# A change to a kernel

A Trainium2 kernel in raw Bass for eight cores. Each change is traced through the code before it is run; then its result is given, and at the end why.

## The inputs

From the reference program:

~~~python
D_MODEL = 1024
BATCH = 1
SEQ = 1024
DEPTH = 2
DEC_BATCH = 8
DEC_SEQ = 4
PAST_LEN = 2048
PAGE_SIZE = 128
D_MIX = D_MODEL
D_A = D_MIX // 2
HEAD_A = 64
N_HEADS_A = D_A // HEAD_A
LORA_W = 64
LORA_A = 64
LORA_G = 128
D_A_PROJ = 3 * D_A + LORA_W + LORA_A + LORA_G
SPLITS_A = (D_A, 2 * D_A, 3 * D_A, 3 * D_A + LORA_W, 3 * D_A + LORA_W + LORA_A)
D_B = D_MIX - D_A
S5_GROUP = 16
N_GROUPS_B = D_B // S5_GROUP
S5_STATE = 64
D_IN_AB = D_A_PROJ + D_B
HEAD_C = 128
HALF_C = HEAD_C // 2
N_HEADS_C = D_MIX // HEAD_C
SCALE_C = HALF_C ** -0.5
Q_BLOCK = 128
D_FF = 4 * D_MODEL
RMS_EPS = 1e-6
GN_EPS = 64e-5
DECAY_SCALE = math.exp(-0.5)
LAMBDA_INIT = 0.8 - 0.6 * math.exp(-0.3 * 1)
NEG_INF = -1e30
F32 = jnp.float32
kernel_name = 'hybrid_rwkv7_s5_diffattn_decoder_step'
~~~

The reference program's inputs, by name, type and shape, before any split over the cores:

~~~text
x_prompt: float32 [1, 1024, 1024]
x_sample: float32 [8, 4, 1024]
state_shift: float32 [8, 1792]
state_wkv: float32 [8, 8, 64, 64]
state_ssm_re: float32 [8, 32, 64]
state_ssm_im: float32 [8, 32, 64]
cache_k: float32 [160, 128, 8, 128]
cache_v: float32 [160, 128, 8, 128]
page_table: int32 [8, 16]
c_prompt: float32 [1, 1024]
c_sample: float32 [8, 1024]
norm_mix: float32 [2, 1024]
norm_mlp: float32 [2, 1024]
norm_f: float32 [1024]
w_ada: float32 [2, 1024, 6144]
b_ada: float32 [2, 6144]
w_out: float32 [2, 1024, 1024]
w_up: float32 [2, 1024, 4096]
w_down: float32 [2, 4096, 1024]
w_in_ab: float32 [1024, 2304]
rwkv_mu: float32 [1792]
rwkv_w0: float32 [512]
rwkv_w_up: float32 [64, 512]
rwkv_a0: float32 [512]
rwkv_a_up: float32 [64, 512]
rwkv_g_up: float32 [128, 512]
rwkv_k_k: float32 [512]
rwkv_k_a: float32 [512]
rwkv_r_k: float32 [8, 64]
rwkv_lnx_w: float32 [512]
rwkv_lnx_b: float32 [512]
s5_lam_re: float32 [32, 64]
s5_lam_im: float32 [32, 64]
s5_log_dt: float32 [32]
s5_b_re: float32 [32, 64, 16]
s5_b_im: float32 [32, 64, 16]
s5_c_re: float32 [32, 16, 64]
s5_c_im: float32 [32, 16, 64]
s5_d: float32 [32, 16]
s5_w_glu: float32 [512, 512]
s5_b_glu: float32 [512]
diff_w_qkv: float32 [1024, 3072]
diff_lq1: float32 [64]
diff_lk1: float32 [64]
diff_lq2: float32 [64]
diff_lk2: float32 [64]
diff_subln: float32 [128]
~~~

## The kernel

This version passes the check below. Parts that the changes do not touch are left out, as marked.

~~~python
import math
from contextlib import ExitStack
import numpy as np
import concourse.bass as bass
from concourse import mybir
F32 = mybir.dt.float32
I32 = mybir.dt.int32
F32R = mybir.dt.float32r
ALU = mybir.AluOpType
ACT = mybir.ActivationFunctionType
AX = mybir.AxisListType
P = 128
# ... lines 13 to 15 left out
TP, NB, TS = 1024, 1, 4
# ... lines 17 to 25 left out
N_PAIR = 4
# ... lines 27 to 52 left out
N_ADA, ADA_FIRST = 48, 8
ADA_PAIR, ADA_S5_FIRST, ADA_S5_LAST = 6, 5, 3
ADA_S5 = range(N_ADA - ADA_S5_FIRST - ADA_S5_LAST, N_ADA)
AT_IN = ADA_FIRST
AT_U = AT_IN + 1 + 2 * N_PAIR + ADA_S5[0] - ADA_FIRST
# ... lines 58 to 67 left out
def ada_batch(j):
    first = ADA_FIRST + j * ADA_PAIR
    return range(first, first + ADA_PAIR if j < N_PAIR - 1 else ADA_S5[0])
def pair_order():
    yield from (("rk", 0), ("v", 0))
    for j in range(N_PAIR):
        if j + 1 < N_PAIR:
            yield from (("rk", j + 1), ("v", j + 1))
        yield from (("ada", n) for n in ada_batch(j))
# ... lines 77 to 79 left out
def at_ada(n):
    if n in ADA_S5:
        return AT_ADA_S5 + n - ADA_S5[0]
    return n if n < ADA_FIRST else AT["ada", n]
# ... lines 84 to 94 left out
    before = [i for i in range(n) if slot_of(i) == slot_of(n)]
    last = before[-1] if before else None
    if n >= SPLIT_END and last < AT_OUT[0]:
        last = SPLIT_END - 1
    return last
def weight_stream(w):
# ... lines 101 to 113 left out
    ada = dense(w["w_ada"][0], 0, 0, 24) + dense(w["w_ada"][1], 0, 0, 24)
    items = ada[:ADA_FIRST] + dense(w_in, 0, 1536, 1)
    for kind, n in pair_order():
        items.append({"rk": [(w_in, n * P, P), (w_in, 512 + n * P, P)], "v": [(w_in, 1024 + n * P, P)]}.get(kind) or ada[n])
    items += dense(w_in, 0, 1792, 2) + [ada[n] for n in ADA_S5] + [[(w["s5_w_glu"], 0, 512)]]
# ... lines 119 to 123 left out
KIND = {step: kind for kind, steps in {
# ... lines 125 to 131 left out
    "post": "mean_sum centered qo_sq var_sum var_read gn_std gate_sum mix_tile",
    "few": "few_sums few_lc few_exp few_clamped few_norm few_ready few_turned few_copied few_grams few_masked few_d2 few_d2_copied "
           "few_d4 few_f few_xy few_xy_copied few_zq few_zq_copied few_du few_du_copied few_state few_square few_var few_var_read few_std "
           "few_gate few_mixed few_out few_out_copied",
    "chunk": "tm_turned tm_ready grams f_first gram_masked d2 d2_copied d2_copied_t d4 d4_copied d4_copied_t d8 d8_added "
             "d8_copied f4p f_level level_p1 level_copied_t q_copied "
             "level_copied level_p2 rhs_ready xy xy_copied zq zt_first zt_ready q_first rw_free o_read "
             "states_turned states_copied",
    "state": "state state_new",
    "s5": "shift_turned shout_ready u_done u_copied s5_turned crow_turned crow_copied ut_turned ut_copied toeplitz by_used etx_turned rotated tm_made us_turned us_saved ut_zero "
          "etx_copied ety_turned ety_copied left h_states y_done gelu_done y_turned y_copied s5_states_turned "
          "sfin_rows d_rows dt_exp angles s5_funcs powers input_powers glu_sig glu_used",
    "attend": "v_done v_copied qs_saved k_turned scores scores_free row_max probs pt_turned pt_copied o_done "
              "o_copied",
    "sample": "qpad_zero qpad s_new page_turned page_copied page_scored page_used s_max s_exp s_coef pts_done "
              "pts_copied os_ready os_copied os_turned os_done o_sq o_std o_normed",
    "own": "x_own h_own k_own v_own q_own own_done own_free own_squares own_summed own_std own_x own_h own_hidden own_relu",
}.items() for step in steps.split()}
class Ledger:
    def __init__(self, nc, ctx, known):
        self.nc, self.ctx, self.known = nc, ctx, known
        self.sems, self.count, self.at = {}, {}, {}
    def sem(self, name):
        if name not in self.sems:
            self.sems[name] = self.ctx.enter_context(self.nc.semaphore(name))
        return self.sems[name]
    def sig(self, engine, *steps, by=1):
        name = f"{engine}_{KIND.get(steps[0][0], steps[0][0])}"
        self.count[name] = self.count.get(name, 0) + by
        for step in steps:
            self.at[step] = (name, self.count[name])
        return self.sem(name), by
    def when(self, *step):
        if self.known is None:
            return self.sem("first_build"), 1
        name, value = self.known[step]
        return self.sem(name), value
    def own(self, engine, step):
        name = f"{engine}_{KIND.get(step[0], step[0])}"
        return self.sem(name), self.count[name]
class Region:
    def __init__(self, buf, size):
        self.buf, self.size, self.at = buf, size, 0
    def take(self, *shape, parts=P):
        n = int(np.prod(shape))
        assert self.at + n <= self.size, (self.at, n, self.size)
        ap = self.buf[0:parts, self.at:self.at + n]
        self.at += n
        if len(shape) == 1:
            return ap
        names = " ".join(f"d{i}" for i in range(len(shape)))
        return ap.rearrange(f"p ({names}) -> p {names}", **{f"d{i}": s for i, s in enumerate(shape)})
def mid(ap, n):
    return ap.unsqueeze(1).to_broadcast([ap.shape[0], n, ap.shape[1]])
def rep(ap, n):
    return ap.unsqueeze(len(ap.shape)).to_broadcast(list(ap.shape) + [n])
def smp(ap):
    return ap[:, TP:T].rearrange("p (b q) -> p b q", q=TS)
S5_ROWS = ("LOGDT", "LI", "DT", "AR", "AI", "MAG8", "FR", "FI", "C1", "S1", "A4R", "A4I", "P8C", "P8S", "LR", "DC",
           "TH", "W1", "W2", "W3", "W4")
U64, UI64, U16, NUI64, L16, L32, L64 = range(7)
U4, UI4, U4B, NUI4, L4 = range(5)
U_HALF = L8 + 1
U_UNITS = 2 * U_HALF
N_TILE, N_STAGE, TILE_LAG = TP // P, 13, 7
N_ALL = N_PAIR * N_TILE
N_POST = 6
S_TM, S_D2, S_D4, S_D8, S_F, S_L1, S_L2, S_M1, S_M2, S_XY, S_ZQ, S_C0, S_C1 = range(N_STAGE)
N16 = N_PAIR * TS
SAMPLE_FIRST, SAMPLE_STEPS = (N_PAIR - 1) * TILE_LAG * N_TILE + 2, 27
def slots():
    for s in range(-TILE_LAG, TILE_LAG * (N_ALL - 1) + N_STAGE + N_POST):
        n, i = divmod(s, TILE_LAG)
        old = (n - 1, i + TILE_LAG) if 0 < n <= N_ALL and i + TILE_LAG < N_STAGE else None
        new = (n, i) if 0 <= n < N_ALL else None
        prep = (n + 1, i) if n + 1 < N_ALL else None
        g, t = divmod(s - N_STAGE, TILE_LAG)
        post = (g, t) if 0 <= g < N_ALL and t < N_POST else None
        step = s - SAMPLE_FIRST if 0 <= s - SAMPLE_FIRST < SAMPLE_STEPS else None
        yield s, old, new, prep, post, step
def fill_plan():
    plan, period = {}, TILE_LAG * N_TILE
    for j in range(N_PAIR - 1):
        first, last = (period * j if j else -TILE_LAG), period * (j + 1) - TILE_LAG
        steps = [("z", j + 1, *divmod(i, KT)) for i in range(3 * len(CHUNKS) * KT)]
        for s in range(first, last):
            plan[s] = steps[len(steps) * (s - first) // (last - first):len(steps) * (s + 1 - first) // (last - first)]
        for s, n in enumerate(ada_batch(j), last):
            plan.setdefault(s, []).append(("ada", n, 0, 0))
            plan.setdefault(s + 1, []).append(("turn", n, 0, 0))
    for i, n in enumerate(ada_batch(N_PAIR - 1)):
        s = period * (N_PAIR - 1) + 3 * i + 1
        plan.setdefault(s, []).append(("ada", n, 0, 0))
        plan.setdefault(s + 1, []).append(("turn", n, 0, 0))
    return plan
def fill_banks():
    bank, before, last, u = {}, {}, {6: None, 7: None}, 0
    for s in sorted(PLAN):
        for kind, x, n, k in PLAN[s]:
            unit = ("z", x, n) if kind == "z" else ("ada", x)
            if unit in bank:
                continue
            b = 6 if kind == "ada" and x in ada_batch(N_PAIR - 1) else 6 + u % 2
            bank[unit], before[unit], last[b], u = b, last[b], unit, u + 1
    return bank, before, last
PLAN = fill_plan()
BANK, BEFORE, LAST_ON = fill_banks()
def unit_free(unit):
    if unit is None:
        return ("mod_biased", ADA_FIRST - 1)
    return ("z_copied", unit[1], unit[2]) if unit[0] == "z" else ("mod_biased", unit[1])
def place(g):
    j, k = divmod(g, N_TILE)
    return j, k, slice(k * P, k * P + P)
def sets_before_scan():
    yield from (("z", 0), ("z", 1), ("z", 2), ("lw", 0), ("la", 0), ("z", 3), ("lw", 1), ("la", 1), ("z", 4))
    for j in range(2, N_PAIR):
        yield from (("lw", j), ("la", j))
class Memory:
    def __init__(self, nc, ctx):
        def sb(name, shape, dt=F32):
            return ctx.enter_context(nc.sbuf_tensor(name, shape, dt))
        def tiles(buf):
            return buf[:, 0:KT * T].rearrange("p (k t) -> p k t", t=T)
        BIG, RING, WORK = KT * T, 8192, 16432
        address = {}
        def buffer(name, size):
            address[name] = (nc.sbuf_base + 31) // 32 * 32
            return sb(name, [P, size])[:, :]
        def rounded(name, buf, first, size):
            return nc.alloc_sbuf_tensor_at(name, [P, size], F32R, offset=address[buf] + 4 * first)[:, :]
        self.xbuf, self.hbuf, self.mbuf = (buffer(n, BIG) for n in ("x_buffer", "h_buffer", "mix_buffer"))
        self.xT, self.hT, self.mT = tiles(self.xbuf), tiles(self.hbuf), tiles(self.mbuf)
        self.ring = buffer("weight_ring", RING).rearrange("p (s c) -> p s c", s=4)
        work = self.work = buffer("work", WORK)
        self.hhi, self.hlo = tiles(rounded("h_hi", "h_buffer", 0, BIG)), tiles(rounded("h_lo", "work", 0, BIG))
        self.mhi, self.mlo = (rounded(n, "mix_buffer", i * 4 * T, 4 * T).rearrange("p (k t) -> p k t", t=T)
                              for i, n in enumerate(("hidden_hi", "hidden_lo")))
        self.whi, self.wlo = ([rounded(f"w_{n}{s}", buf, first + i * 2048, 2048)
                               for s, (buf, first) in enumerate((("work", 12336), ("weight_ring", 4096)))]
                              for i, n in enumerate(("hi", "lo")))
        self.ident, self.mean1, self.bd1 = (sb(n, [P, P]) for n in ("ident", "mean1", "bd1"))
        self.msk = sb("msk", [P, 7, P])
        self.eye = self.msk[:, 0, C64:P]
        self.msk4 = sb("msk4", [N16, 5, N16])
        self.vecT = sb("vecT", [P, P])
        self.bT = sb("bT", [P, 96])
        self.modT = sb("modT", [P, 2, 48, ND])
        self.gain = sb("gain", [P, 2, 2, KT, ND])
        self.condT = sb("condT", [P, KT, 32])
        self.pick = sb("strip_pick", [P, ND])
        self.shiftT = sb("shiftT", [P, ZT, NB])
        self.lastz = sb("lastz", [P, ZT, ND])
        self.edge = sb("chunk_edges", [P, 2, 2])
        self.modrow = sb("modulation_rows", [P, 256])[:, :]
        self.keep = sb("one_minus_mu", [P, ZT])
        self.xo = sb("x_own", [P, KT, TO])[:, :, :]
        self.core = sb("core_sb", [P, 1 + CORES])
        self.pidx = sb("partition_index", [P, 1])
        self.pt = sb("page_table_sb", [P, N_PAGES], I32)
        self.rowidx = sb("page_rows", [P, N_PAGES], I32)
        self.lam = sb("lam", [P, 8])
        self.eps = sb("eps", [P, 4])
        self.banks = ctx.enter_context(nc.psum_tensor("banks", [P, 8, 512], F32))
        self.spill = nc.dram_tensor("x_spill", (P, KT * T), F32, kind="Internal").ap()
        h = self.hbuf
        self.vrows = h[:, 7100:7228]
        self.brows, self.crows, self.csig = h[0:96, 0:P], h[0:ND, 1024:2048], h[0:ND, 6000:7024]
        self.srows = h[0:NB, 2048:2048 + ZT * P]
        self.lrows = h[0:1, 4096:4352]
        norm = work[:, BIG:BIG + 4 * T]
        self.sq = norm[:, 0:2 * T].rearrange("p (i t) -> p i t", i=2)
        self.rstd = norm[:, 2 * T:3 * T]
        self.hid = self.ssq = norm[:, 3 * T:4 * T]
        r = Region(work, WORK)
        self.lorw = r.take(2, 512)
        self.Z = r.take(2, 3, T)
# ... lines 309 to 311 left out
        self.S, self.S1 = r.take(C64), r.take(C64)
# ... lines 313 to 319 left out
        self.LWA = self.xbuf.rearrange("p (i j t) -> p i j t", i=2, j=N_PAIR)
# ... lines 321 to 324 left out
        self.SF = r.take(N_PAIR, C64)
        self.fewZ, self.few_row = r.take(N_PAIR, 3, TS), r.take(N16)
        self.few_lc, self.few_e2, self.few_sq, self.few_rk, self.few_rn, self.few_kn, self.few_bon, self.few_qo, self.few_rv = (
            r.take(N16) for _ in range(9))
        self.few_e1 = r.take(N_PAIR, TS + 1)
# ... lines 330 to 346 left out
        self.fewKB = r.take(2, N_PAIR, P, parts=N16)
        self.fewRHS, self.fewXY = r.take(2, 2, C64, parts=N16), r.take(2, 2, C64, parts=N16)
        self.few_s, self.few_s1, self.few_tt = (r.take(N_PAIR, C64) for _ in range(3))
# ... lines 350 to 444 left out
def sync_program(nc, block, led, m, a, o):
    sig, when = led.sig, led.when
    @block.sync
    def _(sp):
        stream = weight_stream(a)
        def weights(first, last):
            for n in range(first, last):
# ... lines 452 to 476 left out
def gpsimd_program(nc, block, led, m, a, o):
    sig, when = led.sig, led.when
    @block.gpsimd
    def _(pool):
# ... lines 481 to 524 left out
        for _, _, _, prep, post, step in slots():
# ... lines 526 to 528 left out
            if post and post[1] == 3:
                pool.wait_ge(*when("var_read", post[0]))
                inverse_root(m.RV, ("gn_std", post[0]))
# ... lines 532 to 603 left out
def tensor_program(nc, block, led, m):
    sig, when = led.sig, led.when
    banks = m.banks
    @block.tensor
    def _(pe):
# ... lines 609 to 625 left out
        def split_tile(n, lhs_hi, lhs_lo, rhs_hi, rhs_lo, kts, ready=None, used=None):
# ... lines 627 to 630 left out
            for k in range(kts):
                if ready is not None:
                    pe.wait_ge(*when(*ready[k]))
                for w, h, first, end in ((lhs_hi, rhs_hi, True, False), (lhs_hi, rhs_lo, False, False),
                                         (lhs_lo, rhs_hi, False, True)):
                    for c, (t0, t1) in enumerate(CHUNKS):
                        last = mm(banks[:, 3 * (i % 2) + c, 0:t1 - t0], w(k), h(k)[:, t0:t1],
                                  first and k == 0, end and k == kts - 1)
            last.then_inc(*sig("pe", ("set_done", i), *([("split_used", used)] if used is not None else [])))
        def first_split_item(n, src_hi, src_lo, ready):
# ... lines 641 to 646 left out
            for k in range(KT):
                pe.wait_ge(*when(*ready[k]))
                for t in range(2):
                    ts = slice(t * P, t * P + P)
                    for w, h, first, end in ((hi, src_hi, True, False), (hi, src_lo, False, False), (lo, src_hi, False, True)):
                        for c, (t0, t1) in enumerate(CHUNKS):
                            last = mm(banks[:, 3 * ((i + t) % 2) + c, 0:t1 - t0], w[:, k, ts], h[:, k, t0:t1],
                                      first and k == 0, end and k == KT - 1)
# ... lines 655 to 704 left out
        def modulation(first, last):
            for n in range(first, last + 1):
                if n == first and n:
                    pe.wait_ge(*when("mod_biased", n - 1))
                elif n >= first + 2:
                    pe.wait_ge(*when("mod_biased" if n >= first + 3 else "mod_copied", n - 3 if n >= first + 3 else n - 2))
# ... lines 711 to 713 left out
                if n > first:
# ... lines 715 to 729 left out
        def fill(steps):
            for kind, x, n, k in steps:
                unit = ("z", x, n) if kind == "z" else ("ada", x)
                bank = BANK[unit]
                if kind == "turn":
                    strip_turn(x, bank)
                elif kind == "ada":
# ... lines 737 to 749 left out
        def ada(batch):
# ... lines 751 to 775 left out
        for s, old, new, prep, post, step in slots():
# ... lines 777 to 779 left out
            tensor_rwkv_around(pe, led, m, mm, s % TILE_LAG, prep, post)
# ... lines 781 to 784 left out
        for j in range(N_PAIR):
# ... lines 786 to 818 left out
        tensor_s5(pe, led, m, mm, tr, ada)
# ... lines 820 to 947 left out
    sig, when = led.sig, led.when
    j, _, cols = place(g)
    banks, p = m.banks, g % 2
# ... lines 951 to 956 left out
    def cell(bank, ch, i, n=1):
# ... lines 958 to 1002 left out
    elif stage == S_F:
        pe.wait_ge(*when("d8_added", g))
        pe.wait_ge(*when("d8_copied", g))
        pe.wait_ge(*when("tm_ready", g))
        for h, u in enumerate(us):
            for ch, cs in enumerate(HALF):
                mm(cell(b, ch, 2 + h), PW[cs, 0, u, :], FF[cs, u, :])
            for ch, cs in enumerate(HALF):
                last = mm(cell(c, ch, h), m.G4[cs, p, h, A_KK, :], TM[cs, p, 2, HALF[h]])
        last.then_inc(*sig("pe", ("f4p", g)))
    elif stage in (S_L1, S_M1):
        lv = int(stage == S_M1)
        pe.wait_ge(*when("f_level", g, lv))
        if stage == S_L1 and g:
            pe.wait_ge(*when("o_read", g - 1, 0))
        for h, u in enumerate(us):
            for ch, cs in enumerate(HALF):
                mm(cell(a, ch, h), FF[cs, u, :], m.eye[cs, :])
            for ch, cs in enumerate(HALF):
                last = mm(cell(b, ch, h), m.G3[cs, p, h, 1 + lv, :], FF[cs, u, :])
        last.then_inc(*sig("pe", ("level_p1", g, lv)))
    elif stage in (S_L2, S_M2):
        lv = int(stage == S_M2)
        pe.wait_ge(*when("level_copied", g, lv))
        pe.wait_ge(*when("level_copied_t", g, lv))
        for h, u in enumerate(us):
            for ch, cs in enumerate(HALF):
                last = mm(cell(b, ch, 2 + h), FT[cs, u, :], PW[cs, 0, u, :])
        last.then_inc(*sig("pe", ("level_p2", g, lv)))
    elif stage == S_XY:
        pe.wait_ge(*when("f_level", g, 2))
        pe.wait_ge(*when("rhs_ready", g))
        for h, u in enumerate(us):
            for ch, cs in enumerate(HALF):
                last = mm(cell(c, ch, 2 * h, 2), FF[cs, u, :], m.RHS[cs, p, h, :, :])
        last.then_inc(*sig("pe", ("xy", g)))
    elif stage == S_ZQ:
        pe.wait_ge(*when("xy_copied", g))
        X, Y = XY[:, p, 0, :, :], XY[:, p, 1, :, :]
        def each(i, lhs, rhs, start=True, stop=True):
            for h, ch in units:
                cs = HALF[ch]
                ins = mm(cell((b, c)[ch], h, i), lhs(cs, h), rhs(cs, h), start, stop)
            return ins
        def gram(i):
            return lambda cs, h: m.G4[cs, p, h, i, :]
        def turned(i):
            return lambda cs, h: TM[cs, p, i, HALF[h]]
        each(0, lambda cs, h: X[cs, h, :], gram(A_RB))
        each(1, turned(2), gram(A_RK), True, False)
        each(1, lambda cs, h: Y[cs, h, :], gram(A_RB), False, True)
        each(2, lambda cs, h: X[cs, h, :], turned(1))
        each(3, turned(0), turned(2), True, False)
        each(3, turned(1), lambda cs, h: Y[cs, h, :], False, True).then_inc(*sig("pe", ("zq", g)))
    else:
        ch = stage - S_C0
        bank, k = (a, b)[ch], g % N_TILE
        if ch == 0:
            pe.wait_ge(*when("zt_ready", g))
            pe.wait_ge(*when("q_copied", g))
            if g + 1 < N_ALL:
                pe.wait_ge(*when("tm_ready", g + 1))
        pe.wait_ge(*when("state", j, 2 * k + ch))
        for hs in HALF:
            mm(banks[hs, bank, C64:P], m.QTD[hs, 2 * p + ch, 1, :], m.S[hs, :])
        for hs in HALF:
            last = mm(banks[hs, bank, 0:C64], m.S[hs, :], m.ZTt[hs, p, 64 * ch:64 * ch + 64])
        last.then_inc(*sig("pe", ("state_new", g, ch)))
def tensor_rwkv_around(pe, led, m, mm, i, prep, post):
    sig, when = led.sig, led.when
    around, g, q = m.banks[:, 5, :], prep and prep[0], post and post[0]
    def sums(at, lhs, rhs, step):
        mm(around[:, at * P:at * P + P], lhs, rhs).then_inc(*sig("pe", step))
    if i == 1:
        if post:
            pe.wait_ge(*when("qo_sq", q))
            sums(1, m.bd1[:, :], m.SQo, ("var_sum", q))
        if prep:
            if g:
                pe.wait_ge(*when("bon", g - 1))
            pe.wait_ge(*when("prep_sq", g))
            sums(0, m.bd1[:, :], m.SQ, ("kk_sum", g))
    elif i == 3:
        if post:
            pe.wait_ge(*when("var_read", q))
        if prep:
            pe.wait_ge(*when("kk_clamped", g))
            sums(2, m.bd1[:, :], m.RK, ("bonus_sum", g))
        if post:
            j, _, cols = place(q)
            sums(3, m.lorw[:, 1, j * P:j * P + P], m.sgd[:, cols], ("gate_sum", q))
    elif i == TILE_LAG - 1 and post:
        pe.wait_ge(*when("rw_free", q))
        sums(0, m.bd1[:, :], m.QO[:, q % 2, :], ("mean_sum", q))
def tensor_few(pe, led, m, mm, tr, step):
    sig, when = led.sig, led.when
    bank = m.banks[:, 7, :]
    rows = m.banks[0:N16, 7, :]
    halves = (slice(0, C64), slice(C64, P))
    A_KK, A_RK, D_T, A_RB = range(4)
    units = [(j, h, hs) for j in range(N_PAIR) for h, hs in enumerate(halves)]
    if step == 1:
        pe.wait_ge(*when(*unit_free(LAST_ON[7])))
        pe.wait_ge(*when("few_lc"))
        pe.wait_ge(*when("s0_in"))
        mm(bank[:, 0:N16], m.bd1[:, :], m.few_sq)
        mm(bank[:, N16:2 * N16], m.bd1[:, :], m.few_rk)
        for j in range(N_PAIR):
            last = tr(bank[:, 64 + j * C64:64 + j * C64 + C64], m.SOUT[:, 1, j * P:j * P + P])
        last.then_inc(*sig("pe", ("few_sums",)))
    elif step == 5:
        pe.wait_ge(*when("few_ready"))
        for i, src in enumerate((m.few_kb[:, 0, :], m.few_kb[:, 1, :], None, m.few_kr[:, 0, :])):
            last = tr(rows[:, i * P:i * P + P], m.few_v if src is None else src)
        last.then_inc(*sig("pe", ("few_turned",)))
    elif step == 7:
        pe.wait_ge(*when("few_copied"))
        for h in range(2):
            for i in range(2):
                mm(rows[:, h * 80 + 32 * i:h * 80 + 32 * i + 32].rearrange("p (i t) -> p i t", i=2), m.few_kah[:, h, i, :], m.few_kr)
            last = mm(rows[:, h * 80 + 64:h * 80 + 80], m.few_kr[:, 0, :], m.few_kah[:, h, 1, :])
        last.then_inc(*sig("pe", ("few_grams",)))
    elif step == 9:
        pe.wait_ge(*when("few_masked"))
        for h in range(2):
            mm(rows[:, h * N16:h * N16 + N16], m.fewG[:, h, D_T, :], m.fewG3[:, h, :])
            last = mm(rows[:, 64 + h * C64:64 + h * C64 + C64], m.fewG[:, h, A_KK, :], m.fewM[:, 2, halves[h]])
        last.then_inc(*sig("pe", ("few_d2",)))
    elif step == 11:
        pe.wait_ge(*when("few_d2_copied"))
        for h in range(2):
            last = mm(rows[:, h * N16:h * N16 + N16], m.few_pw[:, h, :], m.few_ff[:, h, :])
        last.then_inc(*sig("pe", ("few_d4",)))
    elif step == 13:
        pe.wait_ge(*when("few_f"))
        for h in range(2):
            last = mm(rows[:, h * P:h * P + P], m.few_ff[:, h, :], m.fewRHS[:, h, :, :])
        last.then_inc(*sig("pe", ("few_xy",)))
    elif step == 15:
        pe.wait_ge(*when("few_xy_copied"))
        zz, qq = (bank[:, 32 * i:32 * i + 32].rearrange("p (h t) -> p h t", h=2) for i in range(2))
        mm(zz, m.fewXY[:, 0, :, :], m.fewG[:, :, A_RB, :])
        mm(qq, m.fewM[:, 2, :], m.fewG[:, :, A_RK, :], True, False)
        mm(qq, m.fewXY[:, 1, :, :], m.fewG[:, :, A_RB, :], False, True)
        for j, h, hs in units:
            last = mm(bank[hs, 64 + j * C64:64 + j * C64 + C64], m.fewXY[:, 0, h, :], m.fewKB[:, 1, j, hs])
        last.then_inc(*sig("pe", ("few_zq",)))
    elif step == 17:
        pe.wait_ge(*when("few_zq_copied"))
        for j, h, hs in units:
            out = bank[hs, j * C64:j * C64 + C64]
            mm(out, m.fewKB[:, 0, j, hs], m.fewM[:, 2, hs], True, False)
            mm(out, m.fewKB[:, 1, j, hs], m.fewXY[:, 1, h, :], False, True)
        for j, h, hs in units:
            last = mm(bank[hs, 256 + j * TS:256 + j * TS + TS], m.few_s[hs, j, :], m.few_zt[hs, j * TS:j * TS + TS])
        last.then_inc(*sig("pe", ("few_du",)))
    elif step == 19:
        pe.wait_ge(*when("few_du_copied"))
        for j, h, hs in units:
            mm(bank[hs, j * C64:j * C64 + C64], m.few_tt[hs, j, :], m.few_s[hs, j, :])
        mm(bank[:, 256:256 + N16], m.bd1[:, :], m.few_qo).then_inc(*sig("pe", ("few_state",)))
    elif step == 21:
        pe.wait_ge(*when("few_square"))
        mm(bank[:, 0:N16], m.bd1[:, :], m.few_sq)
        for j in range(N_PAIR):
            last = mm(bank[:, N16 + j * TS:N16 + j * TS + TS], m.lorw[:, 1, j * P:j * P + P], m.sgd[:, TP:T])
        last.then_inc(*sig("pe", ("few_var",)))
    elif step == 25:
        pe.wait_ge(*when("few_mixed"))
        for j in range(N_PAIR):
            last = tr(bank[0:C64, j * P:j * P + P], m.few_s1[:, j, :])
        last.then_inc(*sig("pe", ("few_out",)))
def tensor_s5(pe, led, m, mm, tr, ada):
    sig, when = led.sig, led.when
    banks = m.banks
# ... lines 1178 to 1241 left out
    ada(ADA_S5[:ADA_S5_FIRST])
# ... lines 1243 to 1247 left out
        last = mm(banks[64:128, 7, N_G + g:N_G + g + 1], us, m.ident[0:NB, 0:NB])
# ... lines 1249 to 1254 left out
    for q in range(4):
# ... lines 1256 to 1258 left out
        else:
            pe.wait_ge(*when("by_used", q))
            ada(ADA_S5[ADA_S5_FIRST:])
# ... lines 1262 to 1268 left out
    sig, when = led.sig, led.when
    banks = m.banks
# ... lines 1271 to 1337 left out
def vector_program(nc, block, led, m):
    sig, when = led.sig, led.when
    banks, v = m.banks, nc.vector
    vec = m.vec
    @block.vector
    def _(ve):
# ... lines 1344 to 1445 left out
        ts(m.kac, m.vecT[:, r:r + N_PAIR], -1.0, ALU.mult, 1.0, ALU.add, steps=[("vecs_made",)])
# ... lines 1447 to 1473 left out
        for s, old, new, prep, post, step in slots():
# ... lines 1475 to 1479 left out
            if post:
                vector_rwkv_post(led, m, V_, *post)
# ... lines 1482 to 1642 left out
def vector_rwkv_stage(led, m, V_, g, stage):
    ve, do, tt, ts, stt, cp = (V_[x] for x in ("ve", "do", "tt", "ts", "stt", "cp"))
    when, banks, p = led.when, m.banks, g % 2
# ... lines 1646 to 1650 left out
    def cells(bank, first=0):
        return banks[:, bank, first * C64:first * C64 + P].rearrange("p (u t) -> p u t", t=C64)
# ... lines 1653 to 1684 left out
        q, bank = 2 * k + ch, (a, b)[ch]
# ... lines 1686 to 1698 left out
    when, around, p, M = led.when, m.banks[:, 5, :], g % 2, ALU.mult
# ... lines 1700 to 1728 left out
def vector_rwkv_post(led, m, V_, g, t):
    ve, tt, ts, stt = (V_[x] for x in ("ve", "tt", "ts", "stt"))
    when, around, QO = led.when, m.banks[:, 5, :], m.QO[:, g % 2, :]
# ... lines 1732 to 1735 left out
    elif t == 3:
        ve.wait_ge(*when("var_sum", g))
        ts(m.RV, around[:, P:2 * P], 1.0 / C64, ALU.mult, GN_EPS, ALU.add, steps=[("var_read", g)])
    elif t == 5:
# ... lines 1740 to 1743 left out
        stt(m.mT[:, j, cols], QO, m.vec("rwkv_lnx_b", j), around[:, 3 * P:4 * P], ALU.add, ALU.mult, ("mix_tile", g),
            *([("rwkv_done",)] if g == N_ALL - 1 else []))
def vector_few(led, m, V_, step):
    ve, do, tt, ts, stt, cp = (V_[x] for x in ("ve", "do", "tt", "ts", "stt", "cp"))
    when, M, A = led.when, ALU.mult, ALU.add
    bank, rows = m.banks[:, 7, :], m.banks[0:N16, 7, :]
# ... lines 1750 to 1752 left out
    def four(ap):
        return ap.rearrange("p (j t) -> p j t", j=N_PAIR)
    def per_pair(name):
        r = VEC[name][0]
        return rep(m.vecT[:, r:r + N_PAIR], TS)
# ... lines 1758 to 1770 left out
    elif step == 2:
# ... lines 1772 to 1774 left out
        cp(m.few_s, bank[:, 64:64 + N_PAIR * C64].rearrange("p (j v) -> p j v", j=N_PAIR))
    elif step == 4:
# ... lines 1777 to 1783 left out
        wc = E1[:, :, TS:TS + 1].unsqueeze(1).to_broadcast([P, 2, N_PAIR, TS])
        tt(m.few_kb.rearrange("p i (j t) -> p i j t", j=N_PAIR), m.few_ka.rearrange("p i (j t) -> p i j t", j=N_PAIR), wc, M)
        for h in range(2):
            ts(m.few_kah[:, h, :, :], m.few_ka, m.half[:, h:h + 1], M, steps=[("few_ready",)] if h else ())
    elif step == 6:
# ... lines 1789 to 1791 left out
        rows_of = m.few_rows.unsqueeze(2).to_broadcast([N16, N_PAIR, P])
        for i in range(2):
            tt(m.fewKB[:, i, :, :], mid(m.fewM[:, i, :], N_PAIR), rows_of, M)
# ... lines 1795 to 1811 left out
    elif step == 16:
# ... lines 1813 to 1816 left out
        cp(m.few_tt, bank[:, 64:64 + N_PAIR * C64].rearrange("p (j v) -> p j v", j=N_PAIR), ("few_zq_copied",))
    elif step == 18:
        tt(m.few_s1, m.few_s, E1[:, :, TS:TS + 1].to_broadcast([P, N_PAIR, C64]), M)
        ve.wait_ge(*when("few_du"))
        tt(m.few_s1, m.few_s1, bank[:, 0:N_PAIR * C64].rearrange("p (j v) -> p j v", j=N_PAIR), A)
        tt(m.few_qo, bank[:, 256:256 + N16], m.few_qt, A, ("few_du_copied",))
    elif step == 20:
        ve.wait_ge(*when("few_state"))
        tt(m.few_s1, m.few_s1, bank[:, 0:N_PAIR * C64].rearrange("p (j v) -> p j v", j=N_PAIR), A)
# ... lines 1826 to 1830 left out
    elif step == 24:
# ... lines 1832 to 1836 left out
        tt(m.mT[:, 0:N_PAIR, TP:T], four(m.few_qo), four(bank[:, N16:2 * N16]), M, ("few_mixed",))
# ... lines 1838 to 1840 left out
def vector_s5(nc, led, m, V_):
    when = led.when
    ve, do, tt, ts, stt, cp = (V_[x] for x in ("ve", "do", "tt", "ts", "stt", "cp"))
    banks, v = m.banks, nc.vector
    A, S, M = ALU.add, ALU.subtract, ALU.mult
# ... lines 1846 to 1895 left out
    def double(R, I, first, n, count):
        src, dst = slice(first, first + count), slice(first + n, first + n + count)
        r, i, t = rep(R[:, :, first + n - 1], count), rep(I[:, :, first + n - 1], count), tmp8[:, :, 0:count]
# ... lines 1899 to 1921 left out
    for R, I in ((m.EC, m.ES), (m.FC, m.FS)):
# ... lines 1923 to 2021 left out
    when = led.when
    ve, do, tt, ts, stt, cp, red = (V_[x] for x in ("ve", "do", "tt", "ts", "stt", "cp", "red"))
    banks, v, ident = m.banks, nc.vector, m.ident
# ... lines 2025 to 2089 left out
def scalar_program(nc, block, led, m, a):
    sig, when = led.sig, led.when
    banks, vec = m.banks, m.vec
    @block.scalar
    def _(ac):
# ... lines 2095 to 2138 left out
        def modulation(first, last):
            for n in range(first, last + 1):
                if n < last:
                    ac.wait_ge(*when("mod_sums", n))
                    if n > first:
                        ac.wait_ge(*when("mod_turned", n - 1))
                    cp(m.modrow, banks[:, 6 + n % 2, 0:256], ("mod_copied", n))
                if n > first:
# ... lines 2147 to 2190 left out
        def fill(steps):
            for kind, x, n, k in steps:
# ... lines 2193 to 2195 left out
                elif kind == "ada":
                    mod_row(x, x == ADA_FIRST, BANK["ada", x])
                elif kind == "turn":
                    mod_bias(x, BANK["ada", x])
        def mod_row(n, first, bank):
            ac.wait_ge(*when("mod_sums", n))
            if not first:
# ... lines 2203 to 2207 left out
        def ada(batch):
# ... lines 2209 to 2236 left out
        for s, old, new, prep, post, step in slots():
# ... lines 2238 to 2242 left out
            if post:
                scalar_rwkv_post(ac, led, m, act, *post)
# ... lines 2245 to 2252 left out
        for i, (bank, cnt) in enumerate(((0, 512), (1, 512), (2, 512), (3, 256))):
# ... lines 2254 to 2285 left out
        ada(ADA_S5[:ADA_S5_FIRST])
# ... lines 2287 to 2309 left out
        for q in range(4):
            if q < 3:
                turned_inputs(q + 1)
            else:
                ada(ADA_S5[ADA_S5_FIRST:])
# ... lines 2315 to 2472 left out
    when, banks, p = led.when, m.banks, g % 2
# ... lines 2474 to 2505 left out
    when = led.when
# ... lines 2507 to 2521 left out
    when = led.when
# ... lines 2523 to 2527 left out
def scalar_few(ac, led, m, act, step):
    when, bank = led.when, m.banks[:, 7, :]
    lc = m.few_lc.rearrange("p (j t) -> p j t", j=N_PAIR)
# ... lines 2531 to 2535 left out
    when = led.when
    banks = m.banks
# ... lines 2538 to 2557 left out
def kernel(**inputs):
# ... lines 2559 to 2562 left out
    for c in range(CORES):
        number = np.array([c * OWN] + [float(i == c) for i in range(CORES)], dtype=np.float32)
        maps.append({**shared, **{f"in_{k}": np.ascontiguousarray(inputs[k][c:c + 1]) for k in _BY_SAMPLE}, "in_core": number})
# ... lines 2566 to 2581 left out
~~~

## The check

Each version is built for the chip and then run in the instruction-level simulator with its race detector on. The run must end, and the outputs must be finite and agree with the reference within bounds. A version can fail by a data race, a semaphore race, a deadlock, NaN or inf, wrong values, a read of memory that it has not written, or a refusal by the build. The simulator fills memory that was never written with NaN and refuses most reads of bytes that still belong to an earlier tile.

## Change 1, to the kernel above

~~~diff
--- before.py
+++ after.py
@@ -1083,8 +1083,8 @@
             pe.wait_ge(*when("prep_sq", g))
             sums(0, m.bd1[:, :], m.SQ, ("kk_sum", g))
     elif i == 3:
-        if post:
-            pe.wait_ge(*when("var_read", q))
+        if post and q:
+            pe.wait_ge(*when("mix_tile", q - 1))
         if prep:
             pe.wait_ge(*when("kk_clamped", g))
             sums(2, m.bd1[:, :], m.RK, ("bonus_sum", g))
~~~

### Trace

1. The diff has one hunk, in `tensor_rwkv_around` at `i == 3`. The TensorE wait on `("var_read", q)` under `if post` becomes a wait on `("mix_tile", q - 1)` under `if post and q`. The matmuls that follow are unchanged: `bonus_sum` into columns 256:384 and `gate_sum` into columns 384:512 of `around = m.banks[:, 5, :]`. No buffer, shape or index changes. Both steps belong to kind `"post"`, so they sit on one Vector semaphore at different values.

2. Slot arithmetic. `post` comes from `divmod(s - 13, 7)`, so s = 13 + 7q + t and t = 2, 3, 4, 5 fall at i = 1, 2, 3, 4. `var_sum` q is issued at t = 2, Vector's `var_read` at t = 3, `gate_sum` at t = 4 and `mix_tile` at t = 5. For q = 0 these slots are 15, 16, 17, 18. For q = 15 they are 120 to 123. For q = 31 they are 232 to 235.

3. Could the new wait hang? `mix_tile` q-1 is signalled by Vector at slot 11 + 7q, while the PE wait stands at slot 17 + 7q. For q = 31 that is 228 against 234. Its producer needs `gate_sum` q-1, issued by PE at slot 227. The event is older than the one it replaces, and q = 0 skips it, so no key for tile -1 is looked up. No cycle arises here.

4. Is the gate region itself protected? `stt(m.mT[:, j, cols], QO, ..., around[:, 3 * P:4 * P], ...)` reads columns 384:512 and signals `mix_tile`. The next write to those columns is `gate_sum` for the next tile, and it now waits on exactly that event. This write-after-read closes at byte level.

5. What did the old wait cover? Vector runs `ts(m.RV, around[:, P:2 * P], ...)` after `ve.wait_ge(*when("var_sum", g))`. It reads columns 128:256 of bank 5 on all 128 partitions. PE then writes columns 256:512 of the same bank, also on all partitions. The bytes differ, but the Trainium skill's PSUM page states that a TensorE write and a VectorE read in one bank and quadrant collide even at disjoint columns, and that the hardware does not arbitrate. So `var_read` must be ordered before the writes at i = 3.

6. Does `kk_clamped` supply that order while prep exists? For q = 0, s = 17 gives n = 2, so prep is (3, 3) and PE waits `kk_clamped` 3. The lines that signal `kk_clamped` are left out, so its place relative to `var_read` is not settled from the print. A middle trip, q = 15 at s = 122, gives prep (18, 3) and the same unsettled point.

7. The last trips settle it without prep. `prep` needs n + 1 < 32. For q = 29, s = 220 gives n = 31 and prep is None. For q = 30, s = 227 gives n = 32, prep None, with `old` = (31, 10) still running. For q = 31, s = 234 gives n = 33: `old` needs n <= 32 and `new` needs n < 32, so both are None too.

8. Could other PE work between slots 232 and 234 carry a wait? The few-sample steps occupy slots 170 to 196. `ada_batch(3)` is range(26, 40), 14 strips at slots 169 + 3i, ending at 208 with the turn at 209. The z fill ends before slot 161. So after `var_sum` 31 the printed plans leave nothing for PE before `around` at slot 234.

9. The order for q = 31 is then: PE waits `qo_sq` 31, writes `var_sum` 31, waits `mix_tile` 30, writes `gate_sum` 31. `qo_sq` 31 is older than `var_read` 31, and `mix_tile` 30 was signalled at Vector slot 228. Vector waits only `var_sum` 31 before its read. Neither wait orders the read of columns 128:256 against the write of 384:512; the two can overlap in bank 5, on every quadrant.

10. Does a later event help? `mix_tile` 31 waits on the gate result, but that follows the write. `gn_std` from Pool waits `var_read` for its own use and is not awaited by PE before `gate_sum`. The pair stays unordered.

11. Weighing: no hang and no unwritten operand appear, and the gate columns are guarded. The unordered Vector read and PE write in PSUM bank 5 is certain in the dependency graph at q = 31 and possible at earlier tiles where `kk_clamped` precedes `var_read`. The forecast is a race report as a PSUM bank conflict.

Verdict before the run: it fails with a data race (chance of passing: 7 in 100).

### Result

The version failed with a data race.

~~~text
PsumBankConflict: PSUM bank conflict (core 0): DVE READ(banks) and the earlier PE WRITE(banks) both use PSUM bank 5, partitions 0-31, and nothing orders them: the earlier instruction is PE instruction #625 and engine DVE is only synchronized with PE instructions through #590.
Prior Instruction I-1637 :  PE Matmult out=[dt.float32@banks_set+2944:[[4096, 128], [1, 128]]] in=[dt.float32@work_set+8220:[[16432, 128], [1, 128]], dt.float32@work_set+512:[[16432, 128], [1, 128]]] start_tensor_calc=True stop_tensor_calc=True tile_size=(128, 128) tile_position=(0, 0)  update:S[pe_post]++1
Current Instruction I-16726 : DVE TensorScalarPtr wait:S[pe_post]>=2 out=[dt.float32@mix_buffer_set+7028:[[8224, 128], [1, 128]]] in=[dt.float32@banks_set+2688:[[4096, 128], [1, 128]], 0.015625, 0.00064] op0=AluOpType.mult reverse0=False op1=AluOpType.add reverse1=False apply_transpose=False is_tensor_scalar_addr=False is_scalar_tensor_tensor=False is_tensor_tensor_scan=False negate_second_output=False  update:S[vector_post]++1
~~~

## Why change 1 failed

Another version passed the same check. Against the failing version:

~~~diff
--- before.py
+++ after.py
@@ -212,17 +212,17 @@
 def fill_plan():
     plan, period = {}, TILE_LAG * N_TILE
     for j in range(N_PAIR - 1):
-        first, last = (period * j if j else -TILE_LAG), period * (j + 1) - TILE_LAG
+        first, last = (period * j if j else -TILE_LAG), period * (j + 1) - 2 * ADA_PAIR - 1
         steps = [("z", j + 1, *divmod(i, KT)) for i in range(3 * len(CHUNKS) * KT)]
         for s in range(first, last):
             plan[s] = steps[len(steps) * (s - first) // (last - first):len(steps) * (s + 1 - first) // (last - first)]
-        for s, n in enumerate(ada_batch(j), last):
-            plan.setdefault(s, []).append(("ada", n, 0, 0))
-            plan.setdefault(s + 1, []).append(("turn", n, 0, 0))
+        for i, n in enumerate(ada_batch(j)):
+            plan.setdefault(last + 2 * i, []).append(("ada", n, 0, 0))
+            plan.setdefault(last + 2 * i + 2, []).append(("turn", n, 0, 0))
     for i, n in enumerate(ada_batch(N_PAIR - 1)):
-        s = period * (N_PAIR - 1) + 3 * i + 1
+        s = period * (N_PAIR - 1) + 4 * i + 1
         plan.setdefault(s, []).append(("ada", n, 0, 0))
-        plan.setdefault(s + 1, []).append(("turn", n, 0, 0))
+        plan.setdefault(s + 2, []).append(("turn", n, 0, 0))
     return plan
 def fill_banks():
     bank, before, last, u = {}, {}, {6: None, 7: None}, 0
@@ -1083,8 +1083,8 @@
             pe.wait_ge(*when("prep_sq", g))
             sums(0, m.bd1[:, :], m.SQ, ("kk_sum", g))
     elif i == 3:
-        if post and q:
-            pe.wait_ge(*when("mix_tile", q - 1))
+        if post:
+            pe.wait_ge(*when("var_read", q))
         if prep:
             pe.wait_ge(*when("kk_clamped", g))
             sums(2, m.bd1[:, :], m.RK, ("bonus_sum", g))
~~~

The message names PE I-1637, writing `banks_set+2944`, and DVE I-16726, reading `banks_set+2688`. Bank 5 starts at 5*512 = 2560, so the write is columns 384:512 (`gate_sum`) and the read columns 128:256 (`var_read`). The operand at `work_set+512` is `m.lorw[:, 1, ...]` for pair 0, and `S[pe_post]>=2` is `var_sum` of tile 0, after `mean_sum` at 1. The pair is therefore tile 0.

`if post and q:` skips tile 0 altogether, and for later tiles `mix_tile` of q - 1 is older than `var_read` of q. Vector waits only for `var_sum`; PE issues `gate_sum` two slots later with nothing holding it behind the read. The wait on `kk_clamped` did not order it either, as the message shows: it calls the PE write (#625) the earlier instruction and says that nothing orders the pair, with DVE synchronized with PE only through #590.

The deciding rule is the PSUM page's, and the message applies it: two engines in one bank and quadrant conflict even at disjoint columns. Restoring `if post:` with `pe.wait_ge(*when("var_read", q))` orders the read before the write, a cure. The hunk in `fill_plan` only moves z and strip work that `fill_banks` places on banks 6 and 7; the kernel at the top, which has the old wait without that hunk, passed too. On a chip an overlap would raise `PSUM_COLLISION` and corrupt the read; not run.

The trace in hindsight. Step 5 decided it: it found that the removed wait kept the Vector read of columns 128:256 ahead of PE writes in the same bank, and cited the bank-and-quadrant rule. 

Step 6 left open whether `kk_clamped` supplied the order, since its signalling lines are left out; the result settles that for tile 0 it did not. The trace argued the fault at q = 31, where prep is None, while the run reported q = 0, which step 11 had listed as possible. Step 8 leaned on printed plans with some slot-loop lines left out. No second fault was named.

To carry over. When a wait before a PSUM write is swapped for an older event, check every read by another engine in that bank and quadrants, not only the columns written, and check the first trip that the new condition skips.
